# A change to a kernel

A Trainium2 kernel in raw Bass. Each change is traced through the code before it is run; then its result is given, and at the end why.

## The inputs

From the reference program:

~~~python
D_MODEL = 1024
BATCH = 1
SEQ = 512
DEPTH = 1
DEC_BATCH = 1
DEC_SEQ = 1024
PAST_LEN = 128
RMS_EPS = 1e-6
ATT_HEADS = 4
ATT_QK_DIM = 64
ATT_V_DIM = 2 * ATT_QK_DIM
ATT_WIDTH = ATT_HEADS * ATT_V_DIM
ROPE_DIM = ATT_QK_DIM // 4
ROPE_THETA = 500000.0
Q_BLOCK = 128
SSM_HEADS = 8
SSM_HEAD_DIM = 64
SSM_WIDTH = SSM_HEADS * SSM_HEAD_DIM
SSM_GROUPS = 2
SSM_STATE = 128
CONV_WIDTH = 5
CHUNK = 128
DT_MIN = 0.001
DT_MAX = 0.1
MIX_WIDTH = ATT_WIDTH + SSM_WIDTH
Q_COLS = ATT_HEADS * 2 * ATT_QK_DIM
K_COLS = ATT_HEADS * 2 * ATT_QK_DIM
V_COLS = ATT_WIDTH
Z_COLS = SSM_WIDTH
XBC_COLS = SSM_WIDTH + 2 * SSM_GROUPS * SSM_STATE
DT_COLS = 2 * SSM_HEADS
IN_COLS = Q_COLS + K_COLS + V_COLS + Z_COLS + XBC_COLS + DT_COLS
IN_SPLITS = (Q_COLS, Q_COLS + K_COLS, Q_COLS + K_COLS + V_COLS,
             Q_COLS + K_COLS + V_COLS + Z_COLS,
             Q_COLS + K_COLS + V_COLS + Z_COLS + XBC_COLS)
N_EXPERTS = 16
EXPERT_FF = 1024
CAPACITY_FACTOR = 2
~~~

The reference program's inputs, by name, type and shape:

~~~text
x_prompt: float32 [1, 512, 1024]
x_sample: float32 [1, 1024, 1024]
norm1_g: float32 [1, 1024]
w_in: float32 [1, 1024, 3088]
lam_qk: float32 [1, 4, 64]
attn_sub_g: float32 [1, 128]
conv_w: float32 [1, 5, 1024]
conv_b: float32 [1, 1024]
dt_bias: float32 [1, 2, 8]
a_log: float32 [1, 2, 8]
d_skip: float32 [1, 8]
ssm_norm_g: float32 [1, 512]
w_out: float32 [1, 1024, 1024]
norm2_g: float32 [1, 1024]
w_router: float32 [1, 1024, 16]
w_gate: float32 [1, 16, 1024, 1024]
w_up: float32 [1, 16, 1024, 1024]
w_down: float32 [1, 16, 1024, 1024]
final_g: float32 [1024]
~~~

## The kernel

This version passes the check below. Parts that the changes do not touch are left out, as marked.

~~~python
from contextlib import ExitStack
import concourse.bass as bass
from concourse import mybir
ALU = mybir.AluOpType
ACT = mybir.ActivationFunctionType
AX = mybir.AxisListType
F32 = mybir.dt.float32
F32R = mybir.dt.float32r
BF16 = mybir.dt.bfloat16
U32 = mybir.dt.uint32
P = 128
D = 1024
KT = D // P
CW = 256
BLK = 512
TPB = BLK // P
EPS = 1e-6
# ... lines 18 to 20 left out
NE = 16
# ... lines 22 to 24 left out
SEQS = [(0, 8, (0, 1), 128), (8, 4, (2,), 64)]
NT = 12
CONV_AT = (2, 4, 7, 9, 12, 14, 17, 19)
FIRST_CHUNK = {0: 0, 1: 13, 2: 30}
FIRST_OUT_CHUNK = (26, 43)
MOE_CHUNK = 47
ECH = 12
TILES = 20
TOK = 192
# ... lines 34 to 42 left out
class Order:
    def __init__(self, engine, sem):
        self.engine, self.sem, self.n = engine, sem, 0
    def step(self, ins):
        self.n += 1
        ins.then_inc(self.sem, 1)
    def wait(self):
        self.engine.wait_ge(self.sem, self.n)
    def link(self, ins):
        self.step(ins)
        self.wait()
def hybrid_encoder(nc, x, w_in, w_out, w_moe, params, consts, rope, gains, y):
# ... lines 55 to 57 left out
    def at(name, kb, shape, dt=F32):
        return nc.alloc_sbuf_tensor_at(name, shape, dt, offset=base + int(kb * KB) // 32 * 32)
    def sem(name):
        return ctx.enter_context(nc.semaphore(name))
    with ctx:
# ... lines 63 to 101 left out
        sq = [[at(f"sq{s}{i}", 16 + 16 * i + 8 * (1 - FIRST_OUT_CHUNK[s] % 2), [P, 4, BLK]) for i in range(2)]
# ... lines 103 to 105 left out
        mix_hi = at("mix_hi", 48, [P, KT, 1024], F32R)
        mix_lo = at("mix_lo", 96, [P, KT, 1024], F32R)
        x2 = at("x2", 128, [P, 8, D])
        h2 = at("h2", S0, [P, 4, D])
        h2T = at("h2T", 84, [P, 2, KT, P])
# ... lines 111 to 117 stand in the diff
        xT = at("xT", 56, [P, KT, 2 * TOK], F32R)
        hid = at("hid", 68, [P, KT, 2 * TOK], F32R)
        gr = at("gr", 80, [P, 2, TOK])
        ur = at("ur", 82, [P, 2, TOK])
        sg = at("sg", 84, [P, 2, TOK])
        hm = at("hm", 86, [P, 2, TOK])
        ye_s = at("ye_s", 88, [P, D])
        ye_p = at("ye_p", 92, [64, D])
        tp = at("tp", 96, [64, 2, 2 * CW])
        whi_x = at("whi_x", 128, [P, 2, KT, CW], F32R)
        wlo_x = at("wlo_x", 144, [P, 2, KT, CW], F32R)
        wraw_x = at("wraw_x", S0, [P, 2, KT * CW])
# ... lines 130 to 139 left out
        junk = at("junk", 188.5, [P, D], BF16)
# ... lines 141 to 144 left out
        small = at("small", o, [P, 8, NT])
# ... lines 146 to 152 left out
        topv = at("topv", o + 0.9, [NE, TOK])
        topi = at("topi", o + 1.65, [NE, TOK], U32)
        topf = at("topf", o + 2.4, [NE, TOK])
        o += 0.75
        gate_s = at("gate_s", o + 2.4, [P, NE])
        gate_p = at("gate_p", o + 2.5, [64, NE])
        idx_s = at("idx_s", o + 2.6, [P, NE], U32)
        idx_p = at("idx_p", o + 2.7, [64, NE], U32)
        gcur_s = at("gcur_s", o + 2.8, [P, 1])
        gcur_p = at("gcur_p", o + 2.85, [64, 1])
        gi_s = at("gi_s", o + 2.9, [P, 1], U32)
        gi_p = at("gi_p", o + 2.95, [64, 1], U32)
        si_s = at("si_s", o + 3.0, [P, 1], U32)
        si_p = at("si_p", o + 3.05, [64, 1], U32)
        pmark2 = at("pmark2", o + 3.3, [1, 8])
        fi_s = at("fi_s", o + 3.4, [P, 1], U32)
        fi_p = at("fi_p", o + 3.45, [64, 1], U32)
        pmark = at("pmark", o + 3.2, [1, 8])
# ... lines 171 to 176 left out
        psum = ctx.enter_context(nc.psum_tensor("psum", [P, 8 * 512], F32))
        pb = [psum[:, i * 512:(i + 1) * 512] for i in range(8)]
        z_dram = nc.dram_tensor("z_scratch", (3, P, 4, BLK), F32).ap()
        h2_dram = nc.dram_tensor("h2_scratch", (NT * P, D), F32).ap()
# ... lines 181 to 184 left out
        def p_(name, i=None, n=None):
            a, b = PAR[name]
            return par[:, a:b] if i is None else par[:, a + i:a + i + (n or 1)]
        ident = c("ident")
# ... lines 189 to 199 left out
        col_done, col_out, turn_done, rot_out = sem("col_done"), sem("col_out"), sem("turn_done"), sem("rot_out")
        z_out = [sem("z_out0"), sem("z_out1")]
        conv_done, conv_act = sem("conv_done"), sem("conv_act")
        phase_act, phase_dve, phase_pool = sem("phase_act"), sem("phase_dve"), sem("phase_pool")
# ... lines 204 to 223 left out
        att_done, part_out, x0_in = sem("att_done"), sem("part_out"), sem("x0_in")
        x2_in = [sem(f"x2_in{i}") for i in range(4)]
        op_done = sem("op_done")
        ms2_done = sem("ms2_done")
        ss2_done, rms2_done, h2_done, h2_turned, h2T_out = (sem("ss2_done"), sem("rms2_done"), sem("h2_done"),
                                                            sem("h2_turned"), sem("h2T_out"))
        x2_out = [sem(f"x2_out{i}") for i in range(4)]
        h2_out = [sem(f"h2_out{i}") for i in range(4)]
        lg_done = sem("lg_done")
        rt_v, rt_a, rt_p = sem("rt_v"), sem("rt_a"), sem("rt_p")
        own_dve, own_act, own_pool = sem("own_dve"), sem("own_act"), sem("own_pool")
# ... lines 235 to 240 stand in the diff
        sc_s, sc_p = sem("sc_s"), sem("sc_p")
        y_in = [sem(f"y_in{i}") for i in range(4)]
        fss, fms, frms, fy, y_out = sem("fss"), sem("fms"), sem("frms"), sem("fy"), sem("y_out")
        fix_in, fixed, fix_out = sem("fix_in"), sem("fixed"), sem("fix_out")
        end_in, end_s, end_p, end_done, end_out = (sem("end_in"), sem("end_s"), sem("end_p"), sem("end_done"),
                                                   sem("end_out"))
        half_added, adds_done, scattered = sem("half_added"), sem("adds_done"), sem("scattered")
# ... lines 248 to 250 left out
        def chunk_used(eng, g):
            if g < 0:
                return
            for s in (1, 0):
                if g >= FIRST_OUT_CHUNK[s] and (s == 1 or g < FIRST_CHUNK[2]):
                    nt = SEQS[s][1]
                    done = 4 * SEQS[0][1] if s else 0
                    eng.wait_ge(op_done, done + nt * (g - FIRST_OUT_CHUNK[s] + 1))
                    return
            b = max(b for b in range(3) if g >= FIRST_CHUNK[b])
            eng.wait_ge(col_done, NM * b + min(2 * (g - FIRST_CHUNK[b] + 1), NM))
        def turn_bank(t, q):
            return pb[(6, 4)[t % 2] + q]
        def down_banks(half):
# ... lines 265 to 270 stand in the diff
            return pb[(2, 3, 6, 7)[n % 4]]
        LATE = NE - 2
        def final_tile(t):
            if t < 11:
                return fin[:, t % 7, :]
            return moe_raw[0][:, 0:D]
# ... lines 277 to 280 left out
        def chunk_split(eng, e, j):
            eng.wait_ge(w_lo_done, e * ECH + MOE_CHUNK + j + 1)
# ... lines 283 to 308 left out
        def phase(eng, n, but=None):
            for s in (phase_act, phase_dve, phase_pool):
                if s is not but:
                    eng.wait_ge(s, n)
        @block.sync
        def _(sp):
# ... lines 315 to 342 left out
            def load_moe(e, j):
                sp.wait_ge(w_lo_done, e * ECH + (MOE_CHUNK + j + 1))
# ... lines 345 to 359 left out
            for j in range(ECH):
                load_moe(LATE, j)
                if j == 5:
                    sp.wait_ge(scattered, LATE + 1)
# ... lines 364 to 383 left out
        def _(pool):
# ... lines 385 to 392 left out
            for s, (t0, nt, blocks, cap) in enumerate(SEQS):
                ph = 7 * s
                L = nt * P
# ... lines 396 to 433 left out
                def q_lo(a, pieces):
                    h, i = (4 * a) // nt, (4 * a) % nt
                    for c_, half in pieces:
                        pool.wait_ge(qhi_done, 4 * (t0 + a) + Q_PIECES.index((c_, half)) + 1)
                        rows = slice(64 * c_, 64 * c_ + 64)
                        pool.tensor_tensor(qhl[64 * half:64 * half + 64, a % 2, 2 + c_, :],
                                           qT[rows, h, i * P:i * P + BLK],
                                           qhl[rows, a % 2, c_, :].bitcast(F32), ALU.subtract).then_inc(qlo_done, 1)
# ... lines 442 to 450 left out
                for cc in range(nt):
# ... lines 452 to 455 left out
                    for d in range(2):
                        ins = pool.tensor_tensor(
# ... lines 458 to 490 left out
                for k in (1, 3):
                    pool.wait_ge(mix_hi_done, KT * s + k + 1)
# ... lines 493 to 504 left out
                for j in range(nt):
                    t = t0 + j
                    pool.wait_ge(h2_done, t + 1)
                    if t >= 4:
                        pool.wait_ge(x2_out[t % 4], 16 * (t // 4))
                    pool.dma_start(acc_dram[t * P:(t + 1) * P, :], x2[:, j, :]).then_inc(x2_out[t % 4], 16)
                    pool.dma_start(h2_dram[t * P:(t + 1) * P, :], h2[:, t % 4, :]).then_inc(h2_out[t % 4], 16)
                for i in range(4):
# ... lines 513 to 531 stand in the diff
            def expert(e):
                pool.wait_ge(xturn, (e + 1) * 4)
                gather(e + 1)
# ... lines 535 to 541 stand in the diff
                pool.tensor_tensor(pmark[:, 0:1], pmark[:, 1:2], pmark[:, 2:3], ALU.add).then_inc(adds_done, 1)
                pool.indirect_dma_start(out=acc_dram, in_=ye_s[:, :], in_offset=None, compute_op=ALU.add,
                                        out_offset=bass.IndirectOffsetOnAxis(ap=si_s[:, 0:1], axis=0)
                                        ).then_inc(sc_s, 16)
                pool.indirect_dma_start(out=acc_dram, in_=ye_p[:, :], in_offset=None, compute_op=ALU.add,
                                        out_offset=bass.IndirectOffsetOnAxis(ap=si_p[:, 0:1], axis=0)
                                        ).then_inc(sc_p, 16)
                pool.wait_ge(sc_s, e * 16 + 16)
# ... lines 550 to 559 stand in the diff
                expert(e)
            expert(LATE)
            def rows_at(ap):
                return bass.IndirectOffsetOnAxis(ap=ap[:, 0:1], axis=0)
            pool.indirect_dma_start(out=fix_s[:, :], out_offset=None, in_=acc_dram, in_offset=rows_at(si_s)
                                    ).then_inc(fix_in, 16)
            pool.indirect_dma_start(out=fix_p[:, :], out_offset=None, in_=acc_dram, in_offset=rows_at(si_p)
                                    ).then_inc(fix_in, 16)
            pool.wait_ge(xturn, 4 * NE)
            pool.indirect_dma_start(out=xe_s[:, :], out_offset=None, in_=acc_dram, in_offset=rows_at(gi_s)
# ... lines 570 to 588 left out
        def _(act):
# ... lines 590 to 592 left out
            def split(g):
                act.wait_ge(raw_in[g % 2], 16 * (g // 2 + 1))
                chunk_used(act, g - 2)
                act.activation(whi[:, g % 2, :, :], wraw[:, g % 2, :].rearrange("p (k n) -> p k n", k=KT), ACT.Copy
                               ).then_inc(w_hi_done, 1)
            def rms(t):
# ... lines 599 to 602 left out
                act.activation(small[:, 2, t:t + 1], small[:, 1, t:t + 1], ACT.Sqrt).then_inc(rms_done, 1)
# ... lines 604 to 610 left out
            def end():
# ... lines 612 to 614 left out
                act.activation(mark[0:1, 4:5], mark[0:1, 5:6], ACT.Copy).then_inc(phase_act, 1)
            def use_table(function):
                tables.append(function)
                act.activation(mark2[0:1, len(tables):len(tables) + 1], mark2[0:1, 0:1], function)
            def squares(act, s, a):
# ... lines 620 to 624 left out
                act.activation(osq[:, :].rearrange("p (t n) -> p t n", t=4), oatt[:, i:i + 4, h * P:(h + 1) * P],
                               ACT.Square).then_inc(o_squared, 1)
# ... lines 627 to 630 left out
            act.activation(lamt[:, 2:4], lamt[:, 0:2], ACT.Exp).then_inc(own_act, 1)
            act.activation(stat[:, 0, :], p_("a_log"), ACT.Exp).then_inc(own_act, 1)
# ... lines 633 to 636 left out
            for s, (t0, nt, blocks, cap) in enumerate(SEQS):
                ph = 7 * s
                L = nt * P
# ... lines 640 to 699 left out
                for u in range(4 * nt + 2):
                    U = 4 * t0 + u
                    if u < 4 * nt:
                        sl = prob[s][u % 2]
                        for c_ in range(2):
# ... lines 705 to 707 left out
                            act.activation(sl[:, c_, 0:L], psum[:, 1024 * c_:1024 * c_ + L], ACT.Exp,
                                           bias=ostat[:, 0, 2 * (u % 2) + c_:2 * (u % 2) + c_ + 1],
                                           accum_out=ostat[:, 1, 2 * (u % 2) + c_:2 * (u % 2) + c_ + 1]
                                           ).then_inc(exp_done, 1)
                    if u >= 2:
                        w = u - 2
                        W = 4 * t0 + w
# ... lines 715 to 718 left out
                    if u == 2:
                        act.wait_ge(dt_v, 4 * s + 1)
                        act.activation(dts[:, 2, 0:16 * nt], dts[:, 1, 0:16 * nt], ACT.Exp).then_inc(dt_a, 1)
# ... lines 722 to 733 left out
                act.activation(asum[:, 2, 0:4 * nt], asum[:, 1, 0:4 * nt], ACT.Sqrt).then_inc(orms_done, 1)
                for i in range(nt):
                    act.wait_ge(ot_done, t0 + i + 1)
                    act.activation(qT[:, :, i * P:(i + 1) * P], pb[i % 2][:, :].rearrange("p (h n) -> p h n", h=4),
                                   ACT.Copy, scale=lamt[:, 8:9]).then_inc(ot_out, 1)
# ... lines 739 to 742 left out
                act.activation(dts[:, 8, 0:16 * nt], dts[:, 3, 0:16 * nt], ACT.Exp).then_inc(own_act, 1)
                act.activation(dts[:, 9, 0:16 * nt], dts[:, 4, 0:16 * nt], ACT.Exp).then_inc(dt_a, 1)
# ... lines 745 to 762 left out
                def row_exp(n4):
# ... lines 764 to 767 left out
                    act.activation(er[s][:, n % 4, :], row_bank(n), ACT.Exp).then_inc(e_done, 1)
# ... lines 769 to 791 left out
                for k in range(4):
                    act.activation(mix_hi[:, k, 0:L], qT[:, k, 0:L], ACT.Copy).then_inc(mix_hi_done, 1)
                phase(act, ph + 4, phase_act)
                for q in range(2 * nh):
                    g, hf = q // nh, q % nh
                    for i in range(2):
                        act.activation(sq[s][q // 2][:, 2 * (q % 2) + i, :], xbc[:, 2 * g + i, 2 + hf * BLK:2 + (hf + 1) * BLK],
                                       ACT.Square).then_inc(sq_done, 1)
                for k in range(4, KT):
                    act.activation(mix_hi[:, k, 0:L], xbc[:, k - 4, 2:2 + L], ACT.Copy, scale=p_("ssm_g", k - 4)
                                   ).then_inc(mix_hi_done, 1)
                end()
                phase(act, ph + 5, phase_act)
                act.wait_ge(nsum_done, s + 1)
                act.activation(sums[0:64 * nh, :], pb[6][0:64 * nh, :], ACT.Copy).then_inc(sums_out, 1)
                act.wait_ge(nms_done, s + 1)
                act.activation(dts[:, 1, 0:2 * nt], dts[:, 0, 0:2 * nt], ACT.Sqrt).then_inc(nrms_done, 1)
                for jo in range(4):
                    split(FIRST_OUT_CHUNK[s] + jo + 1)
# ... lines 811 to 830 stand in the diff
                                act.wait_ge(lg_done, t - 1)
# ... lines 832 to 845 stand in the diff
                for kk in pairs:
                    act.wait_ge(xturn, n * 4 + kk + 1)
                    act.activation(xT[:, 2 * kk:2 * kk + 2, 0:TOK], turned(kk), ACT.Copy).then_inc(xhi_done, 1)
            def final_square(n):
                if n < NT:
                    act.wait_ge(y_in[n % 4], 16 * (n // 4 + 1))
                    src, out = final_tile(n), small[:, 0, n:n + 1]
                elif n < 14:
                    act.wait_ge(fix_in, 32)
                    src, out = ((fix_s[:, :], small[:, 4, 0:1]), (fix_p[:, :], small[0:64, 4, 1:2]))[n - 12]
                else:
                    half, i = (0, 0, 1, 1)[n - 14], (0, 1, 1, 0)[n - 14]
                    cols = slice(half * BLK, (half + 1) * BLK)
# ... lines 859 to 863 left out
                act.activation(junk[0:src.shape[0], 0:src.shape[1]], src, ACT.Square, accum_out=out).then_inc(fss, 1)
            def roots(n, src, out):
                act.wait_ge(fms, n)
                act.activation(out, src, ACT.Sqrt).then_inc(frms, 1)
# ... lines 868 to 884 left out
            def expert(e, last, unrolled=True):
                act.activation(mark2[0:1, 15:16], mark2[0:1, 0:1], ACT.Silu)
                for j in range(ECH):
# ... lines 888 to 894 left out
                    if j < 8 and j % 2:
                        for ft in range(2):
                            act.wait_ge(red_done, e * 16 + 4 + 2 * (j - 1) + ft + 1)
                            act.wait_ge(hm_done, e * 8 + 2 + j - 1)
                            act.activation(sg[:, ft, :], gr[:, ft, :], ACT.Silu).then_inc(silu_done, 1)
                    if j in (2, 4, 6, 7):
                        f0 = j - 2 if j < 7 else 6
                        for ft in range(2):
                            act.wait_ge(hm_done, e * 8 + 2 + f0 + ft + 1)
                            act.activation(hid[:, f0 + ft, 0:TOK], hm[:, ft, :], ACT.Copy).then_inc(hhi_done, 1)
# ... lines 905 to 908 left out
                    if j in (9, 11) and last:
                        half = (j - 9) // 2
                        act.wait_ge(tile_done, e * TILES + 2 + 16 + (2 if half == 0 else 3))
                        act.activation(tp[:, half, :], down_banks(half)[1][64:P, :], ACT.Copy).then_inc(tp_done, 1)
# ... lines 913 to 916 left out
                        else:
                            final_square(16)
                            roots(5, small[0:64, 5, 5:6], small[0:64, 6, 5:6])
                            final_square(17)
                            roots(6, small[:, 5, 3:4], small[:, 6, 3:4])
                    elif j in (9, 11):
                        half = (j - 9) // 2
                        bank_s, bank_p = down_banks(half)
                        act.wait_ge(tile_done, e * TILES + 2 + used(j))
                        if half == 0:
                            act.wait_ge(cur_ready, e + 1)
                        act.activation(tp[:, half, :], bank_p[64:P, :], ACT.Copy).then_inc(tp_done, 1)
                        act.activation(ye_s[:, half * BLK:(half + 1) * BLK], bank_s, ACT.Copy,
# ... lines 930 to 937 stand in the diff
            expert(NE - 1, True)
        @block.vector
        def _(dve):
            own = Order(dve, own_dve)
            tt, ts, stt = dve.tensor_tensor, dve.tensor_scalar, dve.scalar_tensor_tensor
            def split(g):
                dve.wait_ge(w_hi_done, g + 1)
                tt(wlo[:, g % 2, :, :], wraw[:, g % 2, :].rearrange("p (k n) -> p k n", k=KT),
                   whi[:, g % 2, :, :].bitcast(F32), ALU.subtract).then_inc(w_lo_done, 1)
            def end():
                dve.memset(mark[0:1, 8:9], 0.0).then_inc(phase_dve, 1)
            def normed(t):
                dve.wait_ge(ss_done, t + 1)
                ts(small[:, 1, t:t + 1], small[:, 0, t:t + 1], 1.0 / D, EPS, ALU.mult, ALU.add).then_inc(ms_done, 1)
# ... lines 952 to 955 left out
            def tokens_lo(t):
                for q in range(2):
                    dve.wait_ge(ht_hi_done, 2 * t + q + 1)
                    at_ = (slice(None), slice(4 * q, 4 * q + 4), slice(t % TPB * P, t % TPB * P + P))
                    tt(ht_lo[at_], turn_bank(t, q).rearrange("p (k n) -> p k n", k=4),
                       ht_hi[at_].bitcast(F32), ALU.subtract).then_inc(ht_lo_done, 1)
            def choose(s, n):
                L, o_ = SEQS[s][1] * P, 128 * s + 8 * n
# ... lines 964 to 967 left out
            def chosen(s):
                cols = slice(128 * s, 128 * s + SEQS[s][3])
# ... lines 970 to 994 left out
            for s, (t0, nt, blocks, cap) in enumerate(SEQS):
                ph = 7 * s
                L = nt * P
# ... lines 998 to 1001 left out
                for b in blocks:
# ... lines 1003 to 1010 left out
                    def second_step(m):
# ... lines 1012 to 1014 left out
                        if m < 16:
# ... lines 1016 to 1025 left out
                            tt(dst, tmp[:, 0, :], tmp[:, 1, :], ALU.add).then_inc(rot_out, 1)
# ... lines 1027 to 1066 left out
                W = 16 * nt
                sl = slice(0, W)
# ... lines 1069 to 1091 left out
                def weights(w):
                    W = 4 * t0 + w
                    sl, o2 = prob[s][w % 2], 2 * (w % 2)
# ... lines 1095 to 1163 left out
                def rows_split():
# ... lines 1165 to 1167 left out
                    for q in range(nt // 2):
                        at_ = 64 * (q % 2)
# ... lines 1170 to 1209 left out
                def combined(cc):
# ... lines 1211 to 1216 left out
                    own.wait()
# ... lines 1218 to 1239 left out
                def att_lo(k):
                    dve.wait_ge(mix_hi_done, KT * s + k + 1)
# ... lines 1242 to 1248 left out
                for k in range(4, KT):
                    dve.wait_ge(mix_hi_done, KT * s + k + 1)
                    stt(out=mix_lo[:, k, 0:L], in0=xbc[:, k - 4, 2:2 + L], scalar=p_("ssm_g", k - 4),
                        in1=mix_hi[:, k, 0:L].bitcast(F32), op0=ALU.mult, op1=ALU.subtract).then_inc(mix_lo_v, 1)
# ... lines 1253 to 1262 left out
                def residual(jo, i):
                    u = nt * jo + i
                    n = 3 * (4 * t0 + u)
                    if u == 0:
                        dve.wait_ge(x0_in, 16 * (s + 1))
                    if jo == 1 and i % 2 == 0:
                        dve.wait_ge(x2_in[i // 2], 16 * (s + 1))
                    a = x2[:, i, jo * CW:(jo + 1) * CW]
                    dve.wait_ge(att_done, 4 * t0 + u + 1)
                    tt(a, a if jo else x0[:, i, :], att_part(nt, jo, i), ALU.add).then_inc(part_out, 1)
                    dve.wait_ge(op_done, 4 * t0 + u + 1)
                    dve.wait_ge(part_out, n + 1)
                    stt(out=a, in0=ssm_part(nt, jo, i, 0), scalar=dts[:, 2, 2 * i:2 * i + 1], in1=a,
                        op0=ALU.mult, op1=ALU.add).then_inc(part_out, 1)
                    dve.wait_ge(part_out, n + 2)
                    stt(out=a, in0=ssm_part(nt, jo, i, 1), scalar=dts[:, 2, 2 * i + 1:2 * i + 2], in1=a,
                        op0=ALU.mult, op1=ALU.add).then_inc(part_out, 1)
                for jo in range(3):
                    for i in range(nt):
                        residual(jo, i)
                        if i == 0:
                            split(FIRST_OUT_CHUNK[s] + jo + 1)
# ... lines 1285 to 1293 stand in the diff
                        if t >= 4:
                            dve.wait_ge(h2_out[t % 4], 16 * (t // 4))
                            dve.wait_ge(h2_turned, 2 * (t - 3))
# ... lines 1297 to 1315 stand in the diff
                dve.wait_ge(rt_a, s + 1)
# ... lines 1317 to 1323 stand in the diff
                if s == 0:
                    tokens_lo(8)
                    tokens_lo(9)
                    end()
                    continue
                for n in range(cap // 8):
# ... lines 1330 to 1345 stand in the diff
            def next_indices(e1):
                dve.tensor_copy(gi_s[:, :], idx_s[:, bass.ds(e1, 1)])
                dve.tensor_copy(gi_p[:, :], idx_p[:, bass.ds(e1, 1)]).then_inc(idx_ready, 1)
            def turned_out(n, pairs):
                for kk in pairs:
                    dve.wait_ge(xhi_done, n * 4 + kk + 1)
                    tt(xT[:, 2 * kk:2 * kk + 2, TOK:2 * TOK],
                       turned(kk), xT[:, 2 * kk:2 * kk + 2, 0:TOK].bitcast(F32), ALU.subtract).then_inc(xlo_done, 1)
            def mean_squares(a, b):
                ts(small[:, 1, a:b], small[:, 0, a:b], 1.0 / D, EPS, ALU.mult, ALU.add).then_inc(fms, 1)
# ... lines 1356 to 1390 left out
            def end_half(e, half, i):
                bank_s, bank_p = down_banks(half)
                cols = slice(half * BLK, (half + 1) * BLK)
# ... lines 1394 to 1403 left out
            def expert(e, last, unrolled=True):
                for j in range(ECH):
                    if j == 0 and not last:
                        dve.wait_ge(xs_in, e * 16 + 16)
                        dve.wait_ge(xp_in, e * 16 + 16)
# ... lines 1409 to 1415 left out
                    elif j == 7:
                        dve.wait_ge(scattered, e + 1)
# ... lines 1418 to 1421 left out
                        dve.tensor_copy(si_p[:, :], idx_p[:, bass.ds(e, 1)]).then_inc(cur_ready, 1)
                    if not (last and j >= ECH - 2):
                        i = j + 2
                        dve.wait_ge(w_hi_done, e * ECH + MOE_CHUNK + i + 1)
                        tt(moe_lo[i % 4], moe_raw[i % 4].rearrange("p (k n) -> p k n", k=KT),
                           moe_hi[i % 4].bitcast(F32), ALU.subtract).then_inc(w_lo_done, 1)
# ... lines 1428 to 1433 left out
                    if j < 8 and j % 2:
                        for ft in range(2):
# ... lines 1436 to 1439 left out
                            tt(hm[:, ft, :], sg[:, ft, :], ur[:, ft, :], ALU.mult).then_inc(hm_done, 1)
# ... lines 1441 to 1451 left out
                    if j in (9, 11) and last:
# ... lines 1453 to 1465 left out
                        else:
                            for n, (rows, a, col) in enumerate(((64, xe_p, 5), (P, xe_s, 3))):
# ... lines 1468 to 1472 left out
                                own.link(dve.reciprocal(small[0:rows, 7, col:col + 1], small[0:rows, 6, col:col + 1]))
                                stt(out=a[0:rows, :], in0=a[0:rows, :], scalar=small[0:rows, 7, col:col + 1],
                                    in1=gain[0:rows, :], op0=ALU.mult, op1=ALU.mult).then_inc(end_done, 1)
                    elif j in (9, 11):
                        half = (j - 9) // 2
                        dve.wait_ge(tp_done, e * 2 + half + 1)
                        a = ye_p[:, half * BLK:(half + 1) * BLK]
                        tt(a, down_banks(half)[1][0:64, :], tp[:, half, :], ALU.add).then_inc(half_added, 1)
                        dve.wait_ge(half_added, e * 2 + half + 2)
# ... lines 1482 to 1490 stand in the diff
            expert(LATE, False)
            expert(NE - 1, True)
        @block.tensor
        def _(pe):
            mm = pe.matmul
            pe.wait_ge(cst_in, 16)
            pe.wait_ge(par_in, 16)
            def split3(out, wh, wl, xh, xl, first, final, **kw):
                mm(out, wh, xh, start=first, stop=False, **kw)
                mm(out, wh, xl, start=False, stop=False, **kw)
                return mm(out, wl, xh, start=False, stop=final, **kw)
# ... lines 1502 to 1513 left out
            for s, (t0, nt, blocks, cap) in enumerate(SEQS):
                ph = 7 * s
                L = nt * P
                if s:
                    phase(pe, ph)
                for b in blocks:
                    def column_tile(m, toks):
                        g = FIRST_CHUNK[b] + m // 2
                        cols = slice(P, 2 * P) if (m % 2 or m == 24) else slice(0, P)
# ... lines 1523 to 1553 left out
                    for m in range(NM):
# ... lines 1555 to 1560 left out
                        column_tile(m, late if m < 2 else slice(0, BLK)).then_inc(col_done, 1)
# ... lines 1562 to 1567 left out
                for u in range(4 * nt + 3):
                    U = 4 * t0 + u
                    if u < 4 * nt:
                        h, i = u // nt, u % nt
                        for c_ in range(2):
# ... lines 1573 to 1578 left out
                            for q in range(L // BLK):
                                kk = khl[:, h % 2, c_, q * BLK:(q + 1) * BLK]
                                sl = qhl[:, (u // 4) % 2, :, (u % 4) * P:(u % 4 + 1) * P]
# ... lines 1582 to 1659 left out
                def diff_of(n4):
# ... lines 1661 to 1666 left out
                    at_ = 32 * b + 4 * u
# ... lines 1668 to 1717 left out
                pe.wait_ge(w_lo_done, FIRST_OUT_CHUNK[s] + 1)
# ... lines 1719 to 1736 left out
                def project(jo, i):
# ... lines 1738 to 1745 left out
                    if jo:
                        pe.wait_ge(part_out, 12 * t0 + before_att)
                        part(att_part(nt, jo, i), jo, i, range(4)).then_inc(att_done, 1)
                    if before_ssm:
                        pe.wait_ge(part_out, 12 * t0 + before_ssm)
                    part(ssm_part(nt, jo, i, 0), jo, i, (4, 5))
                    part(ssm_part(nt, jo, i, 1), jo, i, (6, 7)).then_inc(op_done, 1)
                for jo in range(3):
                    pe.wait_ge(w_lo_done, FIRST_OUT_CHUNK[s] + jo + 1)
# ... lines 1755 to 1765 stand in the diff
                        for q in range(2):
                            for kk in range(4):
                                k = 4 * q + kk
# ... lines 1769 to 1802 stand in the diff
                pe.wait_ge(xs_in, n * 16 + 16)
                pe.wait_ge(xp_in, n * 16 + 16)
                for kk in pairs:
                    if kk >= 2:
                        pe.wait_ge(xlo_done, n * 4 + kk - 1)
                    for i in range(2):
                        k = 2 * kk + i
                        bank = pb[6 + kk % 2]
                        pe.transpose(bank[:, 2 * i * P:(2 * i + 1) * P], xe_s[:, k * P:(k + 1) * P], ident)
                        last = pe.transpose(bank[:, (2 * i + 1) * P:(2 * i + 2) * P], xe_p[:, k * P:(k + 1) * P],
                                            ident)
                    last.then_inc(xturn, 1)
            def expert(e, last_one):
                pe.wait_ge(xlo_done, e * 4 + 4)
                for j in range(8):
                    hi, lo = moe_hi[j % 4], moe_lo[j % 4]
                    pe.wait_ge(w_lo_done, e * ECH + MOE_CHUNK + j + 1)
# ... lines 1820 to 1822 left out
                    for ft in range(2):
# ... lines 1824 to 1826 left out
                        cols = slice(ft * P, (ft + 1) * P)
# ... lines 1828 to 1836 left out
                for half in range(2):
                    hi, lo = down_hi[half], down_lo[half]
                    bank_s, bank_p = down_banks(half)
                    pe.wait_ge(w_lo_done, e * ECH + MOE_CHUNK + 10 + 2 * half)
# ... lines 1841 to 1847 left out
                    def down_prompt():
                        for k in range(KT):
                            mm(bank_p, hid[:, k, P:256], hi[:, :, k, :], start=(k == 0), stop=False)
                            last = mm(bank_p, hid[:, k, P:256], lo[:, :, k, :], start=False, stop=(k == KT - 1))
                        last.then_inc(tile_done, 1)
                    if last_one and half:
                        down_prompt()
                        down_sample()
                    else:
                        down_sample()
# ... lines 1858 to 1864 stand in the diff
def _chunks(w, cols):
    import numpy as np
    return np.stack([np.ascontiguousarray(w[:, c0:c0 + 256].reshape(8, 128, 256).transpose(1, 0, 2)).reshape(128, 2048)
                     for c0 in cols])
def _shape_constants():
    import numpy as np
    i = np.arange(128)
    ident = np.eye(128, dtype=np.float32)
# ... lines 1873 to 1890 left out
def kernel(x_prompt, x_sample, norm1_g, w_in, lam_qk, attn_sub_g, conv_w, conv_b, dt_bias, a_log, d_skip, ssm_norm_g,
# ... lines 1892 to 1901 left out
    cols = [0, 256, 512, 768]
# ... lines 1903 to 1926 left out
~~~

## The check

Each version is built for the chip and then run in the instruction-level simulator with its race detector on. The run must end, and the outputs must be finite and agree with the reference within bounds. A version can fail by a data race, a semaphore race, a deadlock, NaN or inf, wrong values, a read of memory that it has not written, or a refusal by the build. The simulator fills memory that was never written with NaN and refuses most reads of bytes that still belong to an earlier tile.

## Change 1, to the kernel above

~~~diff
--- before.py
+++ after.py
@@ -111,7 +111,6 @@
         gain2 = at("gain2", 92, [P, D])
         aff = at("aff", 80, [P, P])
         aff2 = at("aff2", 80.5, [P, P])
-        lgT = at("lgT", 124, [NE, 1024])
         affT = at("affT", 120, [NE, 1024])
         xe_s = at("xe_s", 48, [P, D])
         xe_p = at("xe_p", 52, [P, D])
@@ -235,6 +234,7 @@
         idx_ready, cur_ready = sem("idx_ready"), sem("cur_ready")
         xs_in, xp_in = sem("xs_in"), sem("xp_in")
         xturn, xhi_done, xlo_done = sem("xturn"), sem("xhi_done"), sem("xlo_done")
+        first_turn, first_hi, first_lo = sem("first_turn"), sem("first_hi"), sem("first_lo")
         tile_done, red_done, silu_done, hm_done = sem("tile_done"), sem("red_done"), sem("silu_done"), sem("hm_done")
         hhi_done, hlo_done = sem("hhi_done"), sem("hlo_done")
         ys_done, tp_done, yp_done = sem("ys_done"), sem("tp_done"), sem("yp_done")
@@ -265,6 +265,11 @@
             return (pb[4], pb[5]) if half == 0 else (pb[2], pb[3])
         def turned(kk):
             return pb[6 + kk % 2].rearrange("p (k n) -> p k n", k=2)[:, :, 0:TOK]
+        def first_bank(kk):
+            return pb[(6, 7, 0, 1)[kk]]
+        def first_banks(q, cols):
+            at_ = (6, 0)[q] * 512
+            return psum[:, at_:at_ + 1024].rearrange("p (k n) -> p k n", k=4)[:, :, cols]
         def used(j):
             return 2 * (j + 1) if j < 8 else 16 + 2 * ((j - 8) // 2 + 1)
         def row_bank(n):
@@ -513,19 +518,31 @@
                     pool.wait_ge(x2_out[i], 16 * (t0 + nt) // 4)
                     pool.wait_ge(h2_out[i], 16 * (t0 + nt) // 4)
                 pool.memset(mark[0:1, 0:1], 0.0).then_inc(phase_pool, 1)
+                if s:
+                    phase(pool, ph + 6)
+                    pool.memset(pmark[:, :], 0.0).then_inc(own_pool, 1)
+                    pool.memset(pmark2[:, :], 0.0).then_inc(scattered, 1)
+                    own.n += 1
+                    own.wait()
+                    pool.wait_ge(idx_ready, 1)
+                    pool.tensor_tensor(pmark[:, 0:1], pmark[:, 1:2], pmark[:, 2:3], ALU.add).then_inc(adds_done, 1)
+                    pool.indirect_dma_start(out=xe_s[:, :], out_offset=None, in_=h2_dram,
+                                            in_offset=bass.IndirectOffsetOnAxis(ap=gi_s[:, 0:1], axis=0)
+                                            ).then_inc(xs_in, 16)
+                    pool.memset(xe_p[64:P, :], 0.0).then_inc(hm_done, 1)
                 pool.memset(mark[0:1, 1:2], 0.0).then_inc(phase_pool, 1)
                 if s == 0:
                     load_tile(10)
                     load_tile(11)
             phase(pool, 14, phase_pool)
             def gather(e1, first=False):
+                pool.wait_ge(adds_done, 1 if first else e1 * 2)
+                pool.wait_ge(idx_ready, 2 if first else e1 + 2)
+                pool.tensor_tensor(pmark[:, 0:1], pmark[:, 1:2], pmark[:, 2:3], ALU.add).then_inc(adds_done, 1)
                 if not first:
-                    pool.wait_ge(adds_done, e1 * 2 - 1)
-                pool.wait_ge(idx_ready, e1 + 1)
-                pool.tensor_tensor(pmark[:, 0:1], pmark[:, 1:2], pmark[:, 2:3], ALU.add).then_inc(adds_done, 1)
-                pool.indirect_dma_start(out=xe_s[:, :], out_offset=None, in_=h2_dram,
-                                        in_offset=bass.IndirectOffsetOnAxis(ap=gi_s[:, 0:1], axis=0)
-                                        ).then_inc(xs_in, 16)
+                    pool.indirect_dma_start(out=xe_s[:, :], out_offset=None, in_=h2_dram,
+                                            in_offset=bass.IndirectOffsetOnAxis(ap=gi_s[:, 0:1], axis=0)
+                                            ).then_inc(xs_in, 16)
                 pool.indirect_dma_start(out=xe_p[0:64, :], out_offset=None, in_=h2_dram,
                                         in_offset=bass.IndirectOffsetOnAxis(ap=gi_p[:, 0:1], axis=0)
                                         ).then_inc(xp_in, 16)
@@ -535,7 +552,7 @@
                 pool.wait_ge(cur_ready, e + 1)
                 pool.wait_ge(ys_done, e * 2 + 3)
                 pool.wait_ge(yp_done, e * 2 + 2)
-                pool.wait_ge(adds_done, e * 2 + 2)
+                pool.wait_ge(adds_done, e * 2 + 3)
                 if e is LATE:
                     for i in range(4):
                         pool.wait_ge(y_in[i], 16)
@@ -550,10 +567,6 @@
                 pool.wait_ge(sc_p, e * 16 + 16)
                 pool.wait_ge(scattered, e + 1)
                 pool.tensor_tensor(pmark[:, 3:4], pmark[:, 1:2], pmark[:, 2:3], ALU.add).then_inc(scattered, 1)
-            pool.memset(pmark[:, :], 0.0).then_inc(own_pool, 1)
-            pool.memset(pmark2[:, :], 0.0).then_inc(scattered, 1)
-            own.n += 1
-            own.wait()
             gather(0, True)
             pool.dma_start(gain[:, :], gains[2]).then_inc(gain_in, 16)
             with pool.Fori(0, LATE) as e:
@@ -811,20 +824,9 @@
                     if s == 0 and jo == 1:
                         rms(8)
                         rms(9)
-                for i in range(nt + 4):
-                    if i < nt:
-                        act.wait_ge(part_out, 3 * (4 * t0 + 3 * nt + i + 1))
-                        if t0 + i:
-                            act.wait_ge(ss2_done, t0 + i)
-                        act.activation(junk[:, :], x2[:, i, :], ACT.Square, accum_out=small[:, 0, i:i + 1]
-                                       ).then_inc(ss2_done, 1)
-                    if 1 <= i <= nt:
-                        act.wait_ge(ms2_done, t0 + i)
-                        act.activation(small[:, 2, i - 1:i], small[:, 1, i - 1:i], ACT.Sqrt).then_inc(rms2_done, 1)
-                    if i == nt:
-                        use_table(ACT.Exp)
-                    if 3 <= i < nt + 3:
-                        t = t0 + i - 3
+                for i in range(nt + 2):
+                    if i >= 2:
+                        t = t0 + i - 2
                         for q in range(2):
                             act.wait_ge(h2_turned, 2 * t + q + 1)
                             if t >= 2:
@@ -832,14 +834,30 @@
                             act.activation(h2T[:, t % 2, 4 * q:4 * q + 4, :],
                                            pb[6 + q][:, :].rearrange("p (k n) -> p k n", k=4), ACT.Copy
                                            ).then_inc(h2T_out, 1)
+                    if i < nt:
+                        act.wait_ge(part_out, 3 * (4 * t0 + 3 * nt + i + 1))
+                        if t0 + i:
+                            act.wait_ge(ss2_done, t0 + i)
+                        act.activation(junk[:, :], x2[:, i, :], ACT.Square, accum_out=small[:, 0, i:i + 1]
+                                       ).then_inc(ss2_done, 1)
+                        act.wait_ge(ms2_done, t0 + i + 1)
+                        act.activation(small[:, 2, i:i + 1], small[:, 1, i:i + 1], ACT.Sqrt).then_inc(rms2_done, 1)
+                    if i == nt - 1:
+                        use_table(ACT.Exp)
                 end()
                 phase(act, ph + 6, phase_act)
-                act.wait_ge(rt_v, 3 * s + 2)
+                act.wait_ge(rt_v, 2 * s + 1)
                 act.activation(aff[:, 0:16 * nt], aff[:, 0:16 * nt], ACT.Exp).then_inc(rt_a, 1)
                 if s == 0:
                     act.wait_ge(op_done, 4 * nt)
                     tokens_hi(8)
                     tokens_hi(9)
+                else:
+                    split(MOE_CHUNK + 1)
+                    act.wait_ge(first_turn, 1)
+                    for q in range(2):
+                        act.activation(xT[:, 4 * q:4 * q + 4, 0:P], first_banks(q, slice(0, P)), ACT.Copy
+                                       ).then_inc(first_hi, 1)
                 end()
             phase(act, 14, phase_act)
             def turned_out(n, pairs):
@@ -930,8 +948,10 @@
                                        scale=gcur_s[:, 0:1]).then_inc(ys_done, 1)
                     if j == 9 and not last:
                         turned_out(e + 1, (2, 3))
-            split(MOE_CHUNK + 1)
-            turned_out(0, range(4))
+            for q in range(2):
+                act.wait_ge(xturn, 2 * q + 2)
+                act.activation(xT[:, 4 * q:4 * q + 4, P:TOK], first_banks(q, slice(P, TOK)), ACT.Copy
+                               ).then_inc(xhi_done, 2)
             with act.Fori(0, LATE) as e:
                 expert(e, False, False)
             expert(LATE, False)
@@ -1285,9 +1305,18 @@
                         if s == 0 and jo == 1 and i in (2, 5):
                             normed(8 if i == 2 else 9)
                 dve.wait_ge(gain_in, 16 * (s + 2))
-                for i in range(nt + 2):
-                    if i >= 2:
-                        j = i - 2
+                for i in range(nt + 1):
+                    if i < nt:
+                        residual(3, i)
+                    if i == 0:
+                        split(FIRST_OUT_CHUNK[s] + 4)
+                    if s and i == 2:
+                        dve.wait_ge(rt_p, 2)
+                        own.step(dve.tensor_copy(gate_s[:, :], pb[5][:, 0:NE]))
+                        own.link(dve.tensor_copy(idx_s[:, :], pb[5][:, 16:16 + NE]))
+                        dve.tensor_copy(gi_s[:, :], idx_s[:, 0:1]).then_inc(idx_ready, 1)
+                    if i >= 1:
+                        j = i - 1
                         t = t0 + j
                         dve.wait_ge(rms2_done, t + 1)
                         own.link(dve.reciprocal(small[:, 3, j:j + 1], small[:, 2, j:j + 1]))
@@ -1297,19 +1326,13 @@
                         stt(out=h2[:, t % 4, :], in0=x2[:, j, :], scalar=small[:, 3, j:j + 1], in1=gain2[:, :],
                             op0=ALU.mult, op1=ALU.mult).then_inc(h2_done, 1)
                     if i < nt:
-                        residual(3, i)
-                    if i == 0:
-                        split(FIRST_OUT_CHUNK[s] + 4)
-                    if 1 <= i <= nt:
-                        dve.wait_ge(ss2_done, t0 + i)
-                        ts(small[:, 1, i - 1:i], small[:, 0, i - 1:i], 1.0 / D, EPS, ALU.mult, ALU.add
+                        dve.wait_ge(ss2_done, t0 + i + 1)
+                        ts(small[:, 1, i:i + 1], small[:, 0, i:i + 1], 1.0 / D, EPS, ALU.mult, ALU.add
                            ).then_inc(ms2_done, 1)
                 dve.wait_ge(lg_done, t0 + nt)
                 end()
                 phase(dve, ph + 6, phase_dve)
-                dve.tensor_copy(lgT[:, 0:L], psum[0:NE, 2048:2048 + L]).then_inc(rt_v, 1)
-                dve.wait_ge(rt_p, 2 * s + 1)
-                lg = pb[0][:, sl].rearrange("p (t n) -> p t n", n=NE)
+                lg = pb[4][:, sl].rearrange("p (t n) -> p t n", n=NE)
                 af = aff[:, sl].rearrange("p (t n) -> p t n", n=NE)
                 own.link(dve.tensor_reduce(aff2[:, 0:nt], lg, AX.X, ALU.max))
                 tt(af, lg, aff2[:, 0:nt].unsqueeze(2).to_broadcast([P, nt, NE]), ALU.subtract).then_inc(rt_v, 1)
@@ -1317,7 +1340,7 @@
                 own.link(dve.tensor_reduce(aff2[:, 16:16 + nt], af, AX.X, ALU.add))
                 own.link(dve.reciprocal(aff2[:, 32:32 + nt], aff2[:, 16:16 + nt]))
                 tt(af, af, aff2[:, 32:32 + nt].unsqueeze(2).to_broadcast([P, nt, NE]), ALU.mult).then_inc(rt_v, 1)
-                dve.wait_ge(rt_p, 2 * s + 2)
+                dve.wait_ge(rt_p, 2 * s + 1)
                 for q in range(L // 512):
                     own.step(dve.tensor_copy(affT[:, q * 512:(q + 1) * 512], pb[2 + q][0:NE, :]))
                 own.wait()
@@ -1330,16 +1353,14 @@
                     choose(s, n)
                 chosen(s)
                 dve.memset(mark[0:1, 9:10], 0.0).then_inc(rt_v, 1)
-                dve.wait_ge(rt_p, 5)
-                for i, (gate, idx) in enumerate(((gate_s, idx_s), (gate_p, idx_p))):
-                    n = SEQS[i][3]
-                    own.step(dve.tensor_copy(gate[:, :], pb[4 + i][0:n, 0:NE]))
-                    own.link(dve.tensor_copy(idx[:, :], pb[4 + i][0:n, 16:16 + NE]))
+                dve.wait_ge(rt_p, 4)
+                own.step(dve.tensor_copy(gate_p[:, :], pb[5][0:64, 0:NE]))
+                own.link(dve.tensor_copy(idx_p[:, :], pb[5][0:64, 16:16 + NE]))
+                dve.tensor_copy(gi_p[:, :], idx_p[:, 0:1]).then_inc(idx_ready, 1)
                 end()
             phase(dve, 14, phase_dve)
             dve.memset(mark[0:1, 10:11], 0.0).then_inc(tile_done, 2)
             dve.memset(mark[0:1, 11:12], 0.0).then_inc(red_done, 4)
-            dve.memset(xe_p[64:P, :], 0.0).then_inc(hm_done, 1)
             dve.memset(mark[0:1, 12:13], 0.0).then_inc(hm_done, 1)
             dve.memset(mark[0:1, 13:14], 0.0).then_inc(ys_done, 1)
             dve.memset(mark[0:1, 14:15], 0.0).then_inc(half_added, 1)
@@ -1482,9 +1503,17 @@
                         ts(a, a, gcur_p[:, 0:1], None, ALU.mult).then_inc(yp_done, 1)
                     if j == 9 and not last:
                         turned_out(e + 1, (2, 3))
-            next_indices(0)
+            def first_low(q, at_):
+                cols = slice(TOK + at_.start, TOK + at_.stop)
+                return tt(xT[:, 4 * q:4 * q + 4, cols], first_banks(q, at_),
+                          xT[:, 4 * q:4 * q + 4, at_].bitcast(F32), ALU.subtract)
+            for q in range(2):
+                dve.wait_ge(first_hi, q + 1)
+                first_low(q, slice(0, P)).then_inc(first_lo, 1)
             split(MOE_CHUNK + 1)
-            turned_out(0, range(4))
+            for q in range(2):
+                dve.wait_ge(xhi_done, 2 * q + 2)
+                first_low(q, slice(P, TOK)).then_inc(xlo_done, 2)
             with dve.Fori(0, LATE) as e:
                 expert(e, False, False)
             dve.wait_ge(gain_in, 16 * 4)
@@ -1755,11 +1784,15 @@
                     for i in range(nt):
                         project(jo, i)
                 pe.wait_ge(w_lo_done, FIRST_OUT_CHUNK[s] + 4)
-                for i in range(nt + 4):
+                for i in range(nt + 3):
                     if i < nt:
                         project(3, i)
-                    if 3 <= i < nt + 3:
-                        t = t0 + i - 3
+                    if s and i == 1:
+                        pe.wait_ge(part_out, 12 * t0 + 9 * nt)
+                        pe.transpose(pb[5][:, 0:NE], topv[:, 0:P], ident[0:NE, 0:NE])
+                        pe.transpose(pb[5][:, 16:16 + NE], topf[:, 0:P], ident[0:NE, 0:NE]).then_inc(rt_p, 1)
+                    if 2 <= i < nt + 2:
+                        t = t0 + i - 2
                         pe.wait_ge(h2_done, t + 1)
                         if t > t0:
                             pe.wait_ge(h2T_out, 2 * t)
@@ -1769,34 +1802,32 @@
                                 last = pe.transpose(pb[6 + q][:, kk * P:(kk + 1) * P], h2[:, t % 4, k * P:(k + 1) * P],
                                                     ident)
                             last.then_inc(h2_turned, 1)
-                    if i >= 4:
-                        j = i - 4
+                    if i >= 3:
+                        j = i - 3
                         pe.wait_ge(h2T_out, 2 * (t0 + j) + 2)
                         for k in range(KT):
-                            last = mm(psum[0:NE, 2048 + j * P:2048 + (j + 1) * P], p_("router", k * NE, NE),
-                                      h2T[:, (t0 + j) % 2, k, :], start=(k == 0), stop=(k == KT - 1))
+                            last = mm(pb[4][:, j * NE:(j + 1) * NE], h2T[:, (t0 + j) % 2, k, :],
+                                      p_("router", k * NE, NE), start=(k == 0), stop=(k == KT - 1))
                         last.then_inc(lg_done, 1)
                 phase(pe, ph + 6)
                 if s == 0:
                     turn_tokens(8)
-                pe.wait_ge(rt_v, 3 * s + 1)
-                for i in range(nt):
-                    last = pe.transpose(pb[0][:, i * NE:(i + 1) * NE], lgT[:, i * P:(i + 1) * P], ident[0:NE, 0:NE])
-                last.then_inc(rt_p, 1)
                 if s == 0:
                     turn_tokens(9)
-                pe.wait_ge(rt_v, 3 * s + 3)
+                pe.wait_ge(rt_v, 2 * s + 2)
                 for i in range(nt):
                     last = pe.transpose(pb[2 + i // 4][0:NE, (i % 4) * P:(i % 4 + 1) * P], aff[:, i * NE:(i + 1) * NE],
                                         ident)
                 last.then_inc(rt_p, 1)
-            pe.wait_ge(rt_v, 7)
-            for i in range(2):
-                n = SEQS[i][3]
-                cols = slice(128 * i, 128 * i + n)
-                pe.transpose(pb[4 + i][0:n, 0:NE], topv[:, cols], ident[0:NE, 0:NE])
-                last = pe.transpose(pb[4 + i][0:n, 16:16 + NE], topf[:, cols], ident[0:NE, 0:NE])
-            last.then_inc(rt_p, 1)
+            pe.wait_ge(xs_in, 16)
+            for k in range(KT):
+                last = pe.transpose(first_bank(k // 2)[:, 2 * (k % 2) * P:2 * (k % 2) * P + P],
+                                    xe_s[:, k * P:(k + 1) * P], ident)
+            last.then_inc(first_turn, 1)
+            pe.wait_ge(rt_v, 5)
+            cols = slice(P, P + 64)
+            pe.transpose(pb[5][0:64, 0:NE], topv[:, cols], ident[0:NE, 0:NE])
+            pe.transpose(pb[5][0:64, 16:16 + NE], topf[:, cols], ident[0:NE, 0:NE]).then_inc(rt_p, 1)
             phase(pe, 14)
             pe.wait_ge(hm_done, 2)
             def turn(n, pairs):
@@ -1858,7 +1889,13 @@
                         down_prompt()
                     if half == 0 and not last_one:
                         turn(e + 1, (2, 3))
-            turn(0, range(4))
+            pe.wait_ge(first_lo, 2)
+            pe.wait_ge(xp_in, 16)
+            for k in range(KT):
+                last = pe.transpose(first_bank(k // 2)[:, (2 * (k % 2) + 1) * P:(2 * (k % 2) + 2) * P],
+                                    xe_p[:, k * P:(k + 1) * P], ident)
+                if k % 4 == 3:
+                    last.then_inc(xturn, 2)
             with pe.Fori(0, NE - 1) as e:
                 expert(e, False)
             expert(NE - 1, True)
~~~

### Trace

1. Hunks in order.
 - `lgT` is dropped; `first_turn`, `first_hi`, `first_lo` are added; `first_bank`/`first_banks` map banks 6, 7, 0, 1.
 - Pool, s=1: `pmark`/`pmark2` memsets, the first `xe_s` gather and the `xe_p[64:P]` memset move before phase 14. The `adds_done` and `idx_ready` targets shift by one.
 - ACT: the norm loop is one trip tighter, `rt_v` targets are renumbered, and `split(MOE_CHUNK + 1)` and the first `xT` half move earlier.
 - DVE: the norm loop is reordered; `gate_s`/`idx_s`/`gi_s` are made at i=2 of s=1 from `pb[5]`; logits are read straight from `pb[4]`; the tail uses `first_low`.
 - PE: logits go untransposed into `pb[4]`, the `lgT` transposes and their wait are removed, early transposes go to `pb[5]` and to banks 6, 7, 0, 1, and the tail turn is split.

2. Does Pool's early part order its memory? `phase(pool, ph + 6)` waits for all three phase counters at 13. `xe_s` (48 to 52 KiB) and `xe_p` (52 to 56) lie under `mix_hi` (48 to 80), whose last PE reads belong to `project`. DVE's phase 13 increment follows `dve.wait_ge(lg_done, t0 + nt)`, which PE signals after `project(3, 3)`, so those reads are over. The DRAM rows of `h2_dram` are covered by the `h2_out` waits just above. This part is ordered.

3. Do Pool's counts meet? `adds_done` is 1 after the early add. `gather(0, True)` waits 1 and makes 2. Expert 0 calls `gather(1)`, which waits 2 and makes 3; `e * 2 + 3` is 3, and the scatter's add makes 4. `gather(2)` waits 4. At e=14, `gather(15)` waits 30, and 2 + 2*14 = 30. `idx_ready`: `gi_s` gives 1, `gi_p` gives 2, and the next `next_indices` gives 3, which is e1+2 for e1=1. `hm_done` reaches 2 from Pool's memset and DVE's memset, and PE waits for both. All balance.

4. ACT, DVE and PE norm loops: is there a cycle? Take a middle trip, i=5 of s=0.
 - ACT copies t=3, needing `h2_turned` 8, which PE gives in its own trip 5 after `h2_done` 4; DVE gave that in trip 4.
 - ACT then squares x2 tile 5 and waits `ms2_done` 6. DVE gives it at the end of its trip 5, after `ss2_done` 6 and after normalizing j=4 on `rms2_done` 5 from ACT's trip 4.
 - PE's logits j=2 need `h2T_out` 6, from ACT's trip 4.
 First trip: ACT squares tile 0 after residual(3,0), and DVE waits `ss2_done` 1 next. Last trip, i=8: DVE normalizes j=7 on `rms2_done` 8. Nothing here waits on a later trip.

5. `rt_v` and `rt_p`. s=0: subtract makes `rt_v` 1 (ACT waits 1), multiply makes 2 (PE waits 2); `rt_p` becomes 1 (DVE waits 1). s=1: the early `topv` turn makes `rt_p` 2 and DVE waits 2; `rt_v` goes 3, 4; `rt_p` 3 meets 2*1+1; the `mark` memset makes `rt_v` 5, and the last turn makes `rt_p` 4. The counts agree, but a matching count does not show what the removed wait used to order; that is step 6.

6. Removed from PE after `phase(pe, ph + 6)`: `pe.wait_ge(rt_v, 3 * s + 1)`, which stood between `turn_tokens(8)` and `turn_tokens(9)`. It held PE until DVE had copied logits from `psum[0:NE, 2048:...]`, banks 4 and 5, into `lgT`. Afterwards DVE read logits from `pb[0]`. What now protects the logits in s=0?
 - The logits lie in `pb[4][:, j * NE:(j + 1) * NE]`, j=0..7, columns 0 to 127 on all 128 partitions.
 - DVE reads them after `phase(dve, 6)`: first `tensor_reduce(aff2[:, 0:nt], lg, ...)`, then, after an `own.link`, `tt(af, lg, ...)`, whose completion makes `rt_v` 1.
 - PE after `phase(pe, 6)` runs `turn_tokens(8)` then `turn_tokens(9)` back to back; only afterwards comes `pe.wait_ge(rt_v, 2 * s + 2)`.
 - `turn_bank(t, q)` is `pb[(6, 4)[t % 2] + q]`. For t=8 that is banks 6 and 7; for t=9 it is banks 4 and 5. `tokens_lo(9)` reads the turned tile through this same function with columns as `p (k n) -> p k n`, k=4, so q=0 of tile 9 fills all of `pb[4]`, logits included.

7. Can something else order them? `phase(pe, 6)` puts PE only after DVE's `end()`, which stands before the reduce. PE is free from the same moment DVE is. The body of `turn_tokens` is left out. It is one routine for a tile number, so natural waits are the normalized tile and the drain of the bank's earlier user, tile 7; `normed(9)` was called at jo=1, i=5, and tile 7 belongs to earlier work, both behind phase 6. `tokens_lo(8)` and `tokens_lo(9)` come after DVE's logits work, but no printed line makes PE wait for them before turning tile 9. ACT's `tokens_hi(8)` follows the Exp, which needs `rt_v` 1, yet PE writes tile 9 to another bank pair than tile 8, so it need not wait for that drain. No printed line orders the writes after the reads.

8. What follows: TensorE writes bank 4 on all quadrants while VectorE may be reading that bank. The Trainium skill's PSUM page states that two engines on one bank and quadrant at once are a collision error, not an arbitration. Beyond the collision, the second read, `tt(af, lg, ...)`, waits for the reduce and may find token data instead of logits. In s=1 no `turn_tokens` runs after `phase(pe, ph + 6)`, so the defect is confined to s=0.

9. The first-expert banks. PE turns `xe_s` after `xs_in` 16 into banks 6, 7, 0, 1, columns 0:128 and 256:384; DVE's routing then uses banks 4, 2 and 5. The later `xe_p` transposes into the same banks wait `first_lo` 2, which follows both ACT's copies (`first_hi`) and DVE's subtractions. `xturn` goes 2, 4, `xhi_done` 2, 4, `xlo_done` 2, 4; ACT's q=0 reads banks 6, 7 while PE writes 0, 1. Columns 0:128 and 128:192 of each 256-wide block match `first_banks`. Ordered and complete.

10. Early `pb[5]` reads: PE waits `part_out` 12*8+36 = 132, all residuals of jo 0 to 2, and DVE waits `rt_p` 2. Whether `att_part` or `ssm_part` with nt=4, jo=3 uses bank 5 is left out. Whether the load of chunk 48 is issued before phase 14, which ACT's moved `split` needs, is left out too. The verdict rests on neither.

11. Weighing: counts and loops hold, and the one printed fault is the bank 4 reuse in s=0, met well before the s=1 changes. It depends on no unusual schedule, since the race detector asks for an ordering and the wait that gave it is removed. Wrong values would be a consequence of the same overlap. The forecast is a data race on PSUM bank 4 between the tile 9 transposes and DVE's reads of the logits.

Verdict before the run: it fails with a data race (chance of passing: 5 in 100).

### Result

The version failed with a data race.

~~~text
PsumBankConflict: PSUM bank conflict (core 0): PE WRITE(psum) and the earlier DVE READ(psum) both use PSUM bank 4, partitions 0-31, and nothing orders them: the earlier instruction is DVE instruction #637 and engine PE is only synchronized with DVE instructions through #636.
Prior Instruction I-4805 : DVE TensorReduce wait:S[phase_pool]>=6 out=[dt.float32@aff2_106_set:[[128, 128], [1, 8]]] in=[dt.float32@psum_set+2048:[[4096, 128], [16, 8], [1, 16]]] op=AluOpType.max axis=AxisListType.X  update:S[own_dve]++1
Current Instruction I-10537 :  PE Matmult wait:S[rot_out]>=26 out=[dt.float32@psum_set+2048:[[4096, 128], [1, 128]]] in=[dt.float32@cst_128_set:[[896, 128], [1, 128]], dt.float32@xin_64_set+1024:[[2048, 128], [1, 128]]] start_tensor_calc=True stop_tensor_calc=True is_transpose=True tile_size=(128, 128) tile_position=(0, 0) 
~~~

## Trying a fix

Steps 6 to 8 found it. The earlier instruction, DVE #637, is the `TensorReduce` of `lg` on bank 4; PE, synchronized only through #636, writes tile 9 there. PE must wait for `rt_v` 1, the subtract's completion, because the subtract reads `lg` last.

~~~diff
--- before.py
+++ after.py
@@ -1814,4 +1814,5 @@
                     turn_tokens(8)
                 if s == 0:
+                    pe.wait_ge(rt_v, 2 * s + 1)
                     turn_tokens(9)
                 pe.wait_ge(rt_v, 2 * s + 2)
~~~

`rt_v` 1 follows both reads of `lg`, as the subtract comes after the linked reduce, so tile 9 can no longer meet them. DVE needs nothing from PE after phase 6 to reach it, so no cycle arises and no count moves. The risk is a fault hidden behind this one in s=1: the early use of bank 5, or the load of chunk 48 before phase 14, both resting on left-out lines. Chance of passing: 82 in 100.

The patched version passed the check.

The run confirms that the wait on `rt_v` closes the reported conflict and brings no deadlock; the patched version was not run on a chip. The patch cures the fault and leaves the direct logits in place. It gives up only the overlap of tile 9's turn with DVE's reduce and subtract. The s=1 risks of the forecast, said there to rest on left-out lines, did not show in this check.

## Why change 1 failed

Two engines on one PSUM bank and quadrant must be ordered: the message says so, and so does the Trainium skill's PSUM page. Before the change, PE's wait for the copy into `lgT` kept tile 9 off the logits. That page reports a collision error and wrong read data on trn2 when such accesses overlap; even without overlap in time the logits could be overwritten before the subtract reads them.

The trace in hindsight. The forecast was right. Step 6 decided it: it mapped tile 9 to banks 4 and 5, saw the logits in bank 4, and saw that the deleted wait had stood between the two token turns. Step 7 reasoned about the left-out body of `turn_tokens` by guessing its "natural waits"; the message settles that doubt, printing a wait on `rot_out` >= 26 and stating how far PE is synchronized with DVE. Step 10 left open `pb[5]` and the load behind the moved `split`; the patched version keeps those lines and passed, so neither fails this check there.

To carry over. When a change deletes a transfer together with its wait and moves the data to another PSUM bank, list what else the wait held back on that engine, and check each later write on it against the new bank's readers.
